# A change to a kernel

A Trainium2 kernel in raw Bass. Each change is traced through the code before it is run; then its result is given, and at the end why.

## The inputs

From the reference program:

~~~python
D_MODEL = 1024
BATCH = 1
SEQ = 512
DEPTH = 1
CHUNK = 64
SSD_HEADS = 16
SSD_HEAD_DIM = 64
SSD_INNER = SSD_HEADS * SSD_HEAD_DIM
SSD_GROUPS = 2
SSD_STATE = 128
SSD_CONV = 4
SSD_SCAN_CHUNK = CHUNK
CONV_DIM = SSD_INNER + 2 * SSD_GROUPS * SSD_STATE
SB_HEADS = 16
SB_HEAD_DIM = 64
SB_INNER = SB_HEADS * SB_HEAD_DIM
SB_BLOCK = 128
N_BRANCH = 2
IN_SIZES = (SSD_INNER, CONV_DIM, SSD_HEADS, SB_INNER, SB_INNER, SB_INNER, SB_INNER, N_BRANCH * D_MODEL)
IN_COLS = sum(IN_SIZES)
EPS = 1e-6
NSA_HEADS = 8
NSA_KV_GROUPS = 2
NSA_HEAD_DIM = 64
CMP_LEN = 32
CMP_STRIDE = 16
CMP_HIDDEN = 128
SLC_LEN = 64
N_SELECT = 16
WINDOW = 512
Q_BLOCK = 128
FORCE_SCORE = 1e4
HGRN_HEADS = 4
HGRN_KEY_DIM = 128
HGRN_VAL_DIM = 128
HGRN_CHUNK = 64
D_FF = -(-8 * D_MODEL // (3 * 256)) * 256
RMS_EPS = 1e-6
NSA_WIDTH = NSA_HEADS * NSA_HEAD_DIM
NSA_KV_WIDTH = NSA_KV_GROUPS * NSA_HEAD_DIM
HGRN_KEY_WIDTH = HGRN_HEADS * HGRN_KEY_DIM
HGRN_VAL_WIDTH = HGRN_HEADS * HGRN_VAL_DIM
def setup_inputs(seed=0):
    out = dict(first_inputs(seed))
    for name, value in second_inputs(seed + 1).items():
        if name != "x":
            out[name + "_2"] = value
    return out
def setup_inputs(seed=0):
    import zlib
    import numpy as np
    out = dict(_drawn_inputs(seed))
    spreads = {}
    factors = {'b_gate': 8.0,
     'd_skip': 2.67,
     'norm_mix_2': 6.008,
     'q_norm_2': 8.0,
     'k_norm_2': 8.0,
     'cmp_pos_k_2': 3.506,
     'hgrn_lb_logits_2': 3.363,
     'hgrn_o_norm_2': 8.0,
     'norm_ffn_2': 16.727,
     'cmp_pos_v_2': 6.54}
    for name, (base, spread) in spreads.items():
        noise = np.random.default_rng([zlib.crc32(name.encode()), seed]).standard_normal(out[name].shape)
        drawn = base * np.exp(spread * noise) if base else spread * noise
        out[name] = jnp.asarray(drawn.astype(out[name].dtype))
    for name, factor in factors.items():
        out[name] = (out[name] * factor).astype(out[name].dtype)
    return out
~~~

## The kernel

This version passes the check below. Parts that the changes do not touch are left out, as marked.

~~~python
from contextlib import ExitStack
import numpy as np
import concourse.bass as bass
from concourse import mybir
ALU = mybir.AluOpType
ACT = mybir.ActivationFunctionType
AX = mybir.AxisListType
F32 = mybir.dt.float32
F32R = mybir.dt.float32r
BF16 = mybir.dt.bfloat16
U8 = mybir.dt.uint8
P = 128
T = 512
D = 1024
NT = T // P
NK = D // P
EPS = 1e-6
NEG = -1e30
HD = 64
SCALE = HD ** -0.5
Z0, XBC0 = 0, 1024
DT0 = XBC0 + 1536
Q0 = DT0 + 16
K0, V0, ZS0, G0 = Q0 + 1024, Q0 + 2048, Q0 + 3072, Q0 + 4096
SH = 16
XC = 12
TAPS = 4
KC0 = 512
KS0, GL0, HQ0, HF0, HI0, HG0 = 768, 1280, 1304, 1816, 2328, 2840
NH = 8
NG = 2
NCMP = 31
CL, CS = 32, 16
HH = 4
DFF = 2816
FFP = ((0, 8), (8, 16), (16, 22))
LEVELS = 9
SLICES = 8
SB_LAG = 2
NSA_LAG = 2
UNITS = NH * NT
BLK = 2048
PIECE = 1024
def weave(*streams, weights=None):
    ends = [np.arange(1, len(s) + 1) for s in streams]
    if weights:
        ends[0] = np.cumsum(weights)
    keyed = [((ends[n][i] - 0.5) / ends[n][-1], n, i, x) for n, s in enumerate(streams) for i, x in enumerate(s)]
    return [x for *_, x in sorted(keyed, key=lambda k: k[:3])]
def plan():
    blocks, tiles, steps = [], [], []
    def tile(kind, i):
        tiles.append((kind, i))
        return len(tiles) - 1
    def feature(w, spans, kinds, srcs):
        gs = [tile(k, i) for k, i in kinds]
        n = len(blocks)
        parts = [(j, k) for j in range(2) for k in range(NK)]
        blocks.append(dict(w=w, form="feature", spans=spans, k0=0, kn=NK, tiles=gs, srcs=srcs, parts=parts, kb=0,
                           total=NK, closing=True))
        return [("gemm", n, s) for s in range(SLICES)]
    def token(w, col, kind, half, src, k0=0, kn=NK):
        gs = [tile(kind, (t, half)) for t in range(NT)]
        a = kn // 2
        out = []
        for j in range(2):
            n = len(blocks)
            parts = [(t, k) for t in range(NT) for k in range(a)]
            blocks.append(dict(w=w, form="token", spans=[(col, 512)], k0=k0 + j * a, kn=a, tiles=gs, srcs=[src] * 4,
                               parts=parts, kb=j * a, total=kn, closing=j == 1))
            out += [("gemm", n, s) for s in range(SLICES)]
        return out
    def turn(name, t, half):
        return ("turn", name, t, half, tile("turn", (name, t, half)))
    def normed(names, halves=(0, 1), gap=2):
        done = []
        stages = [(what, name) for name in names for what in ("norm", "apply")] + ([("turn", names[-1])] if halves else [])
        for row in range(gap * (NT - 1) + len(stages)):
            done.append([])
            for t in range(NT):
                if 0 <= row - gap * t < len(stages):
                    what, name = stages[row - gap * t]
                    done[-1] += [turn(name, t, h) for h in halves] if what == "turn" else [(what, name, t)]
        return done
    def last_block(steps_, rows_):
        out = [steps_[0]]
        for i, row in enumerate(rows_):
            out += steps_[i + 1:i + 2] + row
        return out + steps_[len(rows_) + 1:]
# ... lines 90 to 108 left out
    for half in range(2):
# ... lines 110 to 152 left out
        for half in range(2):
            steps += token("w_down", 512 * half, "down", (a, half), "B", k0=a, kn=e - a)
    return blocks, tiles, steps
def sliced(b, s):
    n = len(b["parts"])
    return b["parts"][s * n // SLICES:(s + 1) * n // SLICES]
def opened(b, s):
    return [b["tiles"][j] for j, k in sliced(b, s) if k == 0 and b["kb"] == 0]
def closed(b, s):
    return [b["tiles"][j] for j, k in sliced(b, s) if k == b["kn"] - 1 and b["closing"]]
BLOCKS, TILES, STEPS = plan()
NB = len(BLOCKS)
READER = {"dt_t": "S", "gates_t": "S", "xbc": "S", "dt": "V", "z": "V", "k": "S", "q": "S", "v": "S", "gate": "S", "y_ssd": "V",
# ... lines 166 to 169 left out
    def __init__(self, size):
        self.size, self.ends, self.count, self.at = size, [], {"V": 0, "S": 0}, {}
    def use(self, key, reader):
        self.count[reader] += 1
        self.at[key] = len(self.ends)
        self.ends.append((reader, self.count[reader]))
    def slot(self, key):
        return self.at[key] % self.size
    def before(self, key):
        i = self.at[key] - self.size
        return self.ends[i] if i >= 0 else None
# ... lines 181 to 204 left out
    bank, before = {}, {}
    groups = {"turn": (4, 6, 7), "dt": (7,), "level": (2, 3), "hout": (2, 3), "turn_qk": (2, 3), "hq": (0, 1), "hf": (0, 1)}
    uses, last = {}, {}
# ... lines 208 to 210 left out
        bank[g] = banks[i % len(banks)]
        before[g] = last.get(bank[g])
        last[bank[g]] = g
    return bank, before, {g: i + 1 for i, g in enumerate(done)}, end
def level_tile(h, n):
    return TILES.index(("level", (h, n)))
BANK, BEFORE, DONE, END = plan_tiles()
# ... lines 218 to 238 left out
AUX = plan_aux()
SIGMOID = {"z", "gate", "z_sb", "gate2", "hg", "hq", "hf", "ff_gate"}
CONSUMER = {"z": 0, "gate": 1, "z_sb": 0, "gate2": 1, "hg": 0, "hq": 0, "hf": 0, "ff_gate": 1}
SIG_TILES = sorted((g for g, (kind, _) in enumerate(TILES) if kind in SIGMOID), key=DONE.get)
FILLS = {"x": "A", "y": "B", "mix": "A", "hgrn": "B", "ffn": "A"}
ROWS = {"x": "norm_pre", "y": "ssd_norm", "mix": "norm_mix", "ffn": "norm_ffn"}
SQUARED = ("x", "y", "mix", "ffn")
SPLIT_TILES = {"z_sb": "B", "ff_up": "B"}
NORMS = [s[1:] for s in STEPS if s[0] == "norm"]
APPLIED = [s[1:] for s in STEPS if s[0] == "apply"]
# ... lines 249 to 251 left out
    order, need, last = [], {}, {}
    def done(key, dst, chunks, tokens=range(NT)):
        order.append(key)
        for k in chunks:
            for t in tokens:
                last[dst, t, k] = len(order)
# ... lines 258 to 274 left out
                    done(("tile", g), SPLIT_TILES[kind], [i if kind == "z_sb" else i[1]])
    return order, need
SPLITS, SPLIT_NEED = plan_splits()
PRODUCTS = [s for s in SPLITS if s[0] in ("tile", "merge")]
class Columns:
    def __init__(self, spans):
        self.spans, self.width = {}, 0
        for name, n in spans:
            self.spans[name] = slice(self.width, self.width + n)
            self.width += n
    def at(self, name):
        return self.spans[name]
CST = Columns([("ident", P), ("tri", P), ("ones", P)])
CSTB = Columns([("ident", P), ("strict", P), ("after", P)])
VEC = Columns([("b_gate", 16), ("conv_w", 48), ("conv_b", 12), ("dt_bias", 16), ("a_log", 16), ("d_skip", 16),
               ("q_norm", 1), ("k_norm", 3), ("lower", 8), ("half", 2)])
CST2 = Columns([("w2", 2 * HD), ("pos", CL), ("heads", 4), ("one", 64)])
CMASK0 = 572
ARENA = 22528
STAT = 700
BANK_LOGITS, BANK_WT, BANK_O = 4, 6, 7
LATE = min(n for n, b in enumerate(BLOCKS) if TILES[b["tiles"][0]][0] == "z_sb") + 1
LAST_DOWN = len(TILES) - 8
MERGE_AFTER = max(n for n, b in enumerate(BLOCKS) if b["w"] == "gate_sb")
TURNS = [s for s in SPLITS if s[0] in ("turn", "nsa")]
def block_of(kind):
    return min(n for n, b in enumerate(BLOCKS) if TILES[b["tiles"][0]][0] == kind)
def end_of(kind, i=None):
    ends = [END[g] for g, (k, j) in enumerate(TILES) if k == kind and i in (None, j)]
    return max(ends)
T_READY = [sum(s[0] == "tile" for s in PRODUCTS[:p + 1]) for p in range(len(PRODUCTS))]
def emit(nc, dram, spill, out):
    ctx = ExitStack()
    with ctx:
        def sb(name, shape, dt=F32):
            return ctx.enter_context(nc.sbuf_tensor(name, shape, dt))
        def sem(name):
            return ctx.enter_context(nc.semaphore(name))
        wraw = [sb(f"wraw{i}", [P, PIECE]) for i in range(2)]
        whi = [sb(f"whi{i}", [P, BLK], F32R) for i in range(2)]
        wlo = [sb(f"wlo{i}", [P, BLK], F32R) for i in range(2)]
        swraw = sb("swraw", [P, NK * 24])
        swhi = sb("swhi", [P, NK * 24], F32R)
        swlo = sb("swlo", [P, NK * 24], F32R)
        a_hi, a_lo = sb("a_hi", [P, NK, T], F32R), sb("a_lo", [P, NK, T], F32R)
        b_hi, b_lo = sb("b_hi", [P, NK, T], F32R), sb("b_lo", [P, NK, T], F32R)
        ACTS = {"A": (a_hi, a_lo), "B": (b_hi, b_lo)}
        cst = sb("cst", [P, CST.width])
        cstb = sb("cstb", [P, CSTB.width], BF16)
        vec = sb("vec", [P, VEC.width])
        zerob = sb("zerob", [P, 2], BF16)
        qz = sb("qz", [P, 2, T])
        stat = sb("stat", [P, STAT])
        arena = sb("arena", [P, ARENA])
        def mem(kb, shape):
            n = int(np.prod(shape))
            v = arena[:, int(kb * 256):int(kb * 256) + n]
            assert kb * 256 + n <= ARENA, (kb, shape)
            if len(shape) == 2:
                v = v.rearrange("p (a b) -> p a b", b=shape[1])
            if len(shape) == 3:
                v = v.rearrange("p (a b c) -> p a b c", b=shape[1], c=shape[2])
            return v
        used = [0]
        def small(n):
            used[0] += n
            assert used[0] <= STAT
            return stat[:, used[0] - n:used[0]]
        bank = [ctx.enter_context(nc.psum_tensor(f"bank{i}", [P, 512], F32)) for i in range(8)]
        ident = cst[:, CST.at("ident")]
# ... lines 345 to 352 left out
        after = cstb[:, CSTB.at("after")]
        def V(name, i=0, n=1):
            a = VEC.at(name).start
            return vec[:, a + i:a + i + n]
# ... lines 357 to 383 left out
        small_t = {"dt": mem(12, [T]), "gates": mem(10, [T])}
# ... lines 385 to 446 left out
        s_cst, s_ident = sem("s_constants"), sem("s_identity")
# ... lines 448 to 453 left out
        s_shi, s_slo = sem("s_small_hi"), sem("s_small_lo")
        s_blk, s_tile = sem("s_block_used"), sem("s_tile_summed")
        s_end = {"V": sem("s_tile_read_v"), "S": sem("s_tile_read_s")}
        s_split = sem("s_chunk_split")
# ... lines 458 to 461 left out
        s_auxend = {"V": sem("s_aux_read_v"), "S": sem("s_aux_read_s")}
# ... lines 463 to 486 left out
        def nsa_logits(u, b):
            kend = P * (u // NH + 1)
            if kend <= 256:
                return bank[BANK_LOGITS + u % 2][:, kend * b:kend * b + kend]
            return bank[BANK_LOGITS + b][:, 0:kend]
        def width(n):
            return BLOCKS[n]["kn"] * sum(c for _, c in BLOCKS[n]["spans"])
        def piece(n, i):
            return slice(PIECE * i, min(PIECE * i + PIECE, width(n)))
        def used_by_pe(n):
            if BLOCKS[n]["closing"]:
                return s_tile, DONE[BLOCKS[n]["tiles"][-1]]
            return s_blk, sum(not b["closing"] for b in BLOCKS[:n + 1])
        def ended(g):
            who, n = END[g]
            if who == "split":
                return s_split, SPLITS.index(n) + 1
            return s_end[who], n
        def sigmoid_ready(g):
            if READER[TILES[g][0]] == "S":
                return ended(g)
            return s_sg, sum(READER[TILES[x][0]] == "V" for x in SIG_TILES[:SIG_TILES.index(g) + 1])
        def end_sem(kind):
            who, n = end_of(kind)
            return s_end[who], n
        def norm_no(name, t):
            return APPLIED.index((name, t)) + 1
        def norm_cols(name, t):
            n = {"y": 2, "qk": 12, "kc": 2, "hgrn": 4}.get(name, 1)
            return n * t, n
        def tile_of(kind, i):
            return TILES.index((kind, i))
        block = ctx.enter_context(nc.Block())
        @block.sync
        def _(sp):
            by_token = lambda ap: ap.rearrange("(a p) d -> p a d", p=P)
            for t in range(NT):
# ... lines 524 to 526 left out
                sp.dma_start(xt[:, t, :], by_token(dram["x"])[:, t, :]).then_inc(s_x[t], 16)
            sp.dma_start(swraw[:, 0:NK * SH], dram["w_dt"]).then_inc(s_sw, 16)
            for n in range(NB):
                for i in range(2):
                    if n >= 1:
                        sp.wait_ge(s_lo, 2 * n + i - 1)
                    cols = piece(n, i)
                    sp.dma_start(wraw[i][:, 0:cols.stop - cols.start], dram["wblk"][n][:, cols]).then_inc(s_w[i], 16)
                if n == 1:
                    sp.dma_start(vec[:, :], dram["vec"]).then_inc(s_cst, 16)
                    sp.dma_start(cstb[:, :], dram["cstb"]).then_inc(s_cst, 16)
                if n == block_of("z") + 3:
                    sp.wait_ge(s_yd, 4 * NT)
# ... lines 540 to 548 left out
                if n == LATE + 4:
# ... lines 550 to 552 left out
                    sp.dma_start(stat[:, CMASK0:CMASK0 + P], dram["cmask"]).then_inc(s_late, 16)
                    sp.dma_start(swraw[:, :], dram["w_gates"]).then_inc(s_sw, 16)
                if n == block_of("kcv") + 1:
                    for t in range(NT):
# ... lines 557 to 567 left out
            for half in range(2):
                for t in range(NT):
                    sp.wait_ge(*ended(LAST_DOWN + 4 * half + t))
                    cols = slice(512 * half, 512 * half + 512)
                    sp.dma_start(by_token(out)[:, t, cols], x2[:, t, cols]).then_inc(s_out, 16)
            sp.wait_ge(s_out, 16 * 2 * NT)
        @block.tensor
        def _(pe):
            def mm(o, lhsT, rhs, start, stop, **kw):
                return nc.tensor.matmul(o, lhsT, rhs, start=start, stop=stop, **kw)
            def free_bank(g):
                if BEFORE[g] is not None:
                    pe.wait_ge(*ended(BEFORE[g]))
            def free_aux(key):
                if AUX.before(key):
                    who, n = AUX.before(key)
                    pe.wait_ge(s_auxend[who], n)
                return bank[4 + AUX.slot(key)]
            split = [0]
            def need_split(n):
                if n > split[0]:
                    pe.wait_ge(s_split, n)
                    split[0] = n
            def gemm(n, s):
# ... lines 592 to 618 left out
                if s == SLICES - 1 and not b["closing"]:
                    last.then_inc(s_blk, 1)
            def turn(name, t, half, g):
                src = {"x": xt, "y": xs, "mix": xn, "hgrn": mixt, "ffn": xn}[name]
                if (name, t, half) == ("x", 0, 0):
                    pe.wait_ge(s_ident, 16)
                pe.wait_ge(*((s_hg, t + 1) if name == "hgrn" else (s_norm, norm_no(name, t))))
                free_bank(g)
                c0 = 512 * half if name != "hgrn" else 0
                for i in range(4):
                    last = nc.tensor.transpose(bank[BANK[g]][:, P * i:P * i + P], src[:, t, c0 + P * i:c0 + P * i + P], ident)
                last.then_inc(s_tile, 1)
            def small_block(kind, g, cols):
                pe.wait_ge(s_slo, 1 if kind == "dt" else 2)
                need_split(SPLIT_NEED["small", kind])
                free_bank(g)
                ps = bank[BANK[g]][0:cols, :]
                for k in range(NK):
                    h, l = swhi[:, cols * k:cols * k + cols], swlo[:, cols * k:cols * k + cols]
                    for i, (w, a) in enumerate(((h, a_hi), (h, a_lo), (l, a_hi))):
                        last = mm(ps, w, a[:, k, :], k == 0 and i == 0, k == NK - 1 and i == 2)
                last.then_inc(s_tile, 1)
            def small_turn(kind, g, cols):
                pe.wait_ge(*end_sem(kind + "_t"))
                free_bank(g)
                for t in range(NT):
                    last = nc.tensor.transpose(bank[BANK[g]][:, cols * t:cols * t + cols],
                                               small_t[kind][0:cols, P * t:P * t + P], ident[0:cols, 0:cols])
                last.then_inc(s_tile, 1)
            def qkturn(i, g):
                pe.wait_ge(s_norm, norm_no("qk", NT - 1))
                free_bank(g)
                for t in range(NT):
                    src = qn_[:, t, i, :] if i < 4 else kst[:, t, P * (i - 4):P * (i - 4) + P]
                    last = nc.tensor.transpose(bank[BANK[g]][:, P * t:P * t + P], src, ident)
                last.then_inc(s_tile, 1)
            def positions():
                pe.wait_ge(s_late, 80)
                for b in range(2):
                    for j in range(CL // 2):
                        last = mm(bank[5][0:1, P * b:P * b + P], pos[:, b, j:j + 1], w1[b][:, j, :], j == 0, j == CL // 2 - 1)
                last.then_inc(s_pos, 1)
            def compress(i):
# ... lines 662 to 682 left out
                if i == 3:
                    pe.wait_ge(s_norm, norm_no("kc", 0))
                    nc.tensor.transpose(bank[4][:, 0:32], kcn[0:32, :], ident[0:32, 0:32]).then_inc(s_kct, 1)
            def cmp(qt, i):
                if i == 0:
# ... lines 688 to 707 left out
            def nsa(u):
# ... lines 709 to 743 left out
                if u < UNITS:
# ... lines 745 to 753 left out
                    if kend <= 256:
                        ps = bank[BANK_LOGITS + u % 2][:, 0:2 * kend].rearrange("p (a b) -> p a b", b=kend)
                        mm(ps, qT[rows_, r, P * qt:P * qt + P], kT[rows_, :, 0:kend], True, False)
                        mm(ps[:, :, kend - P:kend], identb, after.unsqueeze(1).to_broadcast([P, 2, P]), False, True)                            .then_inc(s_nqk, 2)
                    else:
                        for b in range(2):
                            ps = nsa_logits(u, b)
                            mm(ps, qT[rows_, r, P * qt:P * qt + P], kT[rows_, b, 0:kend], True, False)
                            mm(ps[:, kend - P:kend], identb, after, False, True).then_inc(s_nqk, 1)
                if 0 <= w < UNITS:
                    summed(w, 0)
# ... lines 765 to 807 left out
            def xturn(c):
                pe.wait_ge(s_cx, c + 1)
                ps = free_aux(("xturn", c))
                src = cx[:, c % 2, :] if c < 8 else bct[:, c - 8, :]
                for t in range(NT):
                    last = nc.tensor.transpose(ps[:, P * t:P * t + P], src[:, P * t:P * t + P], ident)
                last.then_inc(s_aux, 1)
            def ssd_decay():
                pe.wait_ge(s_dt, 1)
                ps = free_aux("decay")
                mm(ps[:, 0:64], tri, adt, True, True)
                mm(ps[:, 64:128], ones, adt, True, True).then_inc(s_aux, 1)
            def ssd(c, part):
                ts = slice(P * c, P * c + P)
                def y_diag(j):
                    pe.wait_ge(s_attn, 4 * c + j + 1)
                    if j == 0:
                        pe.wait_ge(s_xd, 2 * c + 1)
                        if c >= 1:
                            pe.wait_ge(s_y, c)
                    for i in range(4):
                        h = 4 * j + i
                        last = mm(bank[6 + j // 2][:, (h % 8) * HD:(h % 8) * HD + HD], ee[:, j % 2, i, :],
                                  xdt[:, c % 2, h * HD:h * HD + HD], True, True)
                    last.then_inc(s_yd, 1)
# ... lines 833 to 838 left out
                if part < 4:
                    pe.wait_ge(s_cst, 32)
                    ps = free_aux(("decay", c, part))
                    mm(ps[:, :], identb, after.unsqueeze(1).to_broadcast([P, 4, P]), True, False)
                    n = 4 * c + part
                    pe.wait_ge(s_tri, n + 1)
                    mm(ps[:, :], ones_r, b_hi[:, n % 4, :], False, False)
                    mm(ps[:, :], ones_r, b_lo[:, n % 4, :], False, True).then_inc(s_aux, 1)
                    if part >= 1:
                        y_diag(part - 1)
                if part == 4:
                    if c > 0:
                        pe.wait_ge(s_st, 2 * c)
                        for g in range(2):
                            ps = free_aux(("y_off", c, g))
                            mm(ps[:, :], bct[:, 2 + g, ts], state[:, g, :], True, True).then_inc(s_aux, 1)
                    y_diag(3)
                    if c < NT - 1:
# ... lines 857 to 861 left out
            def stick(u):
                if u < SH * NT:
# ... lines 864 to 873 left out
                    mm(ps[:, 0:kend], qz[:, h % 2, P * qt:P * qt + P], kf[:, h // 2, 0:kend], True, False)
                    mm(ps[:, kend - P:kend], identb, strict, False, True).then_inc(s_qk, 1)
                v = u - SB_LAG
                if 0 <= v < SH * NT:
# ... lines 878 to 926 left out
        def _(act):
            A = nc.scalar.activation
            chain = [0]
            def link(ins):
                chain[0] += 1
                ins.then_inc(s_ac, 1)
                act.wait_ge(s_ac, chain[0])
            def round_weights(n, i):
                if n >= NB:
                    return
                act.wait_ge(s_w[i], 16 * (n + 1))
                if n >= 2 and i == 0:
                    act.wait_ge(*used_by_pe(n - 2))
                cols = piece(n, i)
                A(whi[n % 2][:, cols], wraw[i][:, 0:cols.stop - cols.start], ACT.Copy).then_inc(s_hi, 1)
            def round_small(kind):
                cols = NK * (SH if kind == "dt" else 24)
                act.wait_ge(s_sw, 16 if kind == "dt" else 32)
                if kind == "gates":
                    act.wait_ge(s_tile, DONE[tile_of("dt", 0)])
                A(swhi[:, 0:cols], swraw[:, 0:cols], ACT.Copy).then_inc(s_shi, 1)
            def sigmoid(g, kind, i):
                k = SIG_TILES.index(g)
                if k >= 2:
                    o = SIG_TILES[k - 2]
                    act.wait_ge(*ended(o + CONSUMER[TILES[o][0]]))
                bias = 0.0
                if kind in ("gate", "gate2"):
                    bias = V("b_gate", i + (8 if kind == "gate2" else 0))
                ins = A(sgt[:, k % 2, :], bank[BANK[g]][:, :], ACT.Sigmoid, bias=bias)
                ins.then_inc(s_end["S"] if READER[kind] == "S" else s_sg, 1)
            def conv_sigmoid(i):
                act.wait_ge(s_conv, i + 1)
                if i >= 2:
                    act.wait_ge(s_cx, i - 1)
                A(csig[:, i % 2, :], cacc[:, i % 2, :], ACT.Sigmoid).then_inc(s_csig, 1)
            def tile(g):
                kind, i = TILES[g]
                ps = bank[BANK[g]]
                if kind in ("dt", "y_ssd", "y_sb", "out2", "down"):
                    return
                act.wait_ge(s_tile, DONE[g])
                if kind == "xbc":
                    if i >= 2:
                        act.wait_ge(s_conv, i - 1)
                    A(craw[:, i % 2, :], ps[:, :], ACT.Copy).then_inc(s_end["S"], 1)
                    if i >= 1:
                        conv_sigmoid(i - 1)
                    if i == XC - 1:
                        conv_sigmoid(i)
                if kind in SIGMOID:
                    if kind == "z" and i == (0, 0):
                        act.wait_ge(s_y, NT)
                    sigmoid(g, kind, i)
                if kind in ("z_sb", "ff_up"):
                    p = PRODUCTS.index(("tile", g))
                    act.wait_ge(s_t, T_READY[p])
                    c = i if kind == "z_sb" else i[1]
                    A(b_hi[:, c, :], tt[:, p % 2, :], ACT.Copy).then_inc(s_tround, 1)
                if kind == "kv":
                    src = ps[:, :].rearrange("p (a b c) -> p a b c", b=2, c=P)
                    pair = lambda ap: ap.rearrange("p (a b) -> p a b", b=P)
                    A(pair(kst[:, i[0], :]), src[:, :, 0, :], ACT.Copy)
                    A(pair(vst[:, i[0], :]), src[:, :, 1, :], ACT.Copy).then_inc(s_end["S"], 1)
                if kind == "qn":
                    A(qt_[:, i[0], :], ps[:, :], ACT.Copy).then_inc(s_end["S"], 1)
                if kind == "kcv":
                    A(kcf[:, i, :], ps[:, :], ACT.Copy).then_inc(s_end["S"], 1)
                    if i == 1:
                        act.wait_ge(*ended(g))
                        for g_ in range(NG):
                            for later in range(2):
                                act.dma_start(kc2[HD * later:HD * later + HD, :, g_, 0:T - later],
                                              kcf[HD * g_:HD * g_ + HD, :, later:T]).then_inc(s_kc2, 16)
                if kind == "hi":
                    A(hit[:, i[0], :], ps[:, :], ACT.Copy).then_inc(s_end["S"], 1)
                if kind == "k":
                    A(kf[:, i, :], ps[:, :], ACT.Copy).then_inc(s_end["S"], 1)
                if kind == "q":
                    A(qf[:, i, :], ps[:, :], ACT.Copy).then_inc(s_end["S"], 1)
                if kind == "v":
                    t, half = i
                    A(vt[:, t, 512 * half:512 * half + 512], ps[:, :], ACT.Copy).then_inc(s_end["S"], 1)
                if kind == "out1":
                    t, half = i
                    A(oraw[:, t, 512 * half:512 * half + 512], ps[:, :], ACT.Copy)
                    if i == (0, 0):
                        act.wait_ge(s_mg, NK)
                    link(A(sgt[:, 0, :], ps[:, :], ACT.Square, accum_out=sso[:, 2 * t + half:2 * t + half + 1]))
                    act.sem_inc(s_end["S"], 1)
            def root(name, t):
                act.wait_ge(s_rec, NORMS.index((name, t)) + 1)
                a, n = norm_cols(name, t)
                r = nss[name][0:32 if name == "kc" else P, a:a + n]
                A(r, r, ACT.Sqrt).then_inc(s_rt, 1)
            def norm(name, t):
# ... lines 1023 to 1036 left out
                elif name in SQUARED:
                    A(junk[:, t, :], src[:, t, :], ACT.Square, accum_out=nss[name][:, t:t + 1]).then_inc(s_ss, 1)
            def turn(name, t, half, g):
                act.wait_ge(s_tile, DONE[g])
                A(ACTS[FILLS[name]][0][:, 4 * half:4 * half + 4, P * t:P * t + P],
                  bank[BANK[g]][:, :].rearrange("p (a b) -> p a b", b=P), ACT.Copy).then_inc(s_round, 1)
            def stick(u):
                if u < SH * NT:
# ... lines 1045 to 1055 left out
                if 0 <= v < SH * NT:
                    kend = P * (v % NT + 1)
                    act.wait_ge(s_tr, v + 1)
                    if v >= 2:
                        act.wait_ge(s_pv, v - 1)
                    A(sb_wT[:, v % 2, 0:kend], bank[BANK_WT][:, 0:kend], ACT.Copy).then_inc(s_wT, 1)
            def dt_part(i):
                if i == 1:
                    act.wait_ge(s_dte, 1)
                    A(t64[1], t64[1], ACT.Exp).then_inc(s_ex, 1)
                    A(aexp, V("a_log", 0, SH), ACT.Exp).then_inc(s_ex, 1)
                if i == 2:
                    act.wait_ge(s_dte, 2)
                    A(t64[1], t64[1], ACT.Ln).then_inc(s_ex, 1)
            def small_gates(g):
                act.wait_ge(s_tile, DONE[g])
                A(gl, bank[BANK[g]][:, 0:96], ACT.Sigmoid).then_inc(s_end["S"], 1)
            def compress(i):
                if i == 0:
                    act.wait_ge(s_hidz, 1)
                    act.wait_ge(s_hid, 1)
                    for b in range(2):
                        A(hid[:, b, :, 0:NCMP], bank[4][:, 64 * b:64 * b + 64].rearrange("p (a b) -> p a b", b=32)[:, :, 0:NCMP],
                          ACT.Gelu_apprx_tanh).then_inc(s_gelu, 1)
                if i == 1:
                    root("kc", 0)
                if i == 3:
                    act.wait_ge(s_kct, 1)
                    A(kcT, bank[4][:, 0:32], ACT.Copy, scale=V("k_norm", 0)).then_inc(s_kcr, 1)
            def cmp(qt, i):
                if i == 0:
                    act.wait_ge(s_cs, qt + 1)
                    A(cs_[qt % 2][:, :, :], cs_[qt % 2][:, :, :], ACT.Exp).then_inc(s_ce, 1)
                if i == 2:
                    act.wait_ge(s_ctr, qt + 1)
                    A(cpT[:, qt, :, :], bank[5][:, 0:256].rearrange("p (a b) -> p a b", b=P), ACT.Copy).then_inc(s_cpt, 1)
            def nsa(u):
                def read_turned(v, b):
                    kend = P * (v // NH + 1)
                    if kend <= 256 and b == 0:
                        return
                    act.wait_ge(s_ntr, 2 * v + b + 1)
                    if v >= 1:
                        act.wait_ge(s_npv, 2 * v + b - 1)
                    if kend <= 256:
                        A(npT[:, :, 0:kend], bank[BANK_WT][:, 0:2 * kend].rearrange("p (a b) -> p a b", b=kend), ACT.Copy)                            .then_inc(s_npt, 2)
                    else:
                        A(npT[:, b, 0:kend], bank[BANK_WT][:, 0:kend], ACT.Copy).then_inc(s_npt, 1)
                v, w = u - NSA_LAG, u - NSA_LAG - 1
                if 0 <= v < UNITS:
# ... lines 1106 to 1114 left out
                if 0 <= v < UNITS:
                    read_turned(v, 1)
                if w >= 0 and w % NH == NH - 1:
                    qt = w // NH
                    act.wait_ge(s_npv, 2 * w + 2)
                    A(b_hi[:, 0:4, P * qt:P * qt + P], bank[BANK_O][:, :].rearrange("p (a b) -> p a b", b=P), ACT.Copy)\
                        .then_inc(s_round, 1)
            for s in STEPS:
                if s == ("apply", "x", NT - 1):
                    round_small("dt")
                if s[0] == "small":
                    if s[1] == "dt":
                        for i in range(2):
                            round_weights(0, i)
                    act.wait_ge(s_tile, DONE[s[2]])
                    cols = SH if s[1] == "dt" else 24
                    if s[1] == "gates":
                        act.wait_ge(s_hlb, 1)
                        A(lbs, lbs, ACT.Sigmoid).then_inc(s_hlb, 1)
                        act.wait_ge(s_norm, norm_no("qk", NT - 1))
                    A(small_t[s[1]][0:cols, :], bank[BANK[s[2]]][0:cols, :], ACT.Copy).then_inc(s_end["S"], 1)
                if s[0] == "dt":
                    dt_part(s[1])
                if s[0] == "smallturn" and s[1] == "gates":
                    small_gates(s[2])
                if s[0] == "apply":
                    root(*s[1:])
                if s[0] == "pos":
                    round_small("gates")
                    act.wait_ge(s_pos, 1)
                    A(posr[0:1, :], bank[5][0:1, 0:2 * P], ACT.Copy).then_inc(s_posr, 1)
                if s[0] == "qkturn":
                    i, g = s[1:]
                    act.wait_ge(s_tile, DONE[g])
                    dst = qT[:, i, :] if i < 4 else kT[:, i - 4, :]
                    A(dst, bank[BANK[g]][:, :], ACT.Copy,
                      scale=V("q_norm") if i < 4 else V("k_norm", i - 3)).then_inc(s_end["S"], 1)
                if s[0] == "compress":
                    compress(s[1])
# ... lines 1154 to 1196 left out
                if s[0] == "merge":
                    c = s[1]
                    if c == 0:
                        act.wait_ge(*used_by_pe(MERGE_AFTER))
                        act.wait_ge(s_mg, NK)
                    A(a_hi[:, c, :], mg[:, c, :], ACT.Copy).then_inc(s_tround, 1)
        @block.vector
        def _(dve):
# ... lines 1205 to 1207 left out
            def link(ins):
                chain[0] += 1
                ins.then_inc(s_vc, 1)
                dve.wait_ge(s_vc, chain[0])
            def mark(ins):
                chain[0] += 1
                ins.then_inc(s_vc, 1)
                return chain[0]
            def rest_of_weights(n, i):
                if n >= NB:
                    return
                dve.wait_ge(s_hi, 2 * n + i + 1)
                cols = piece(n, i)
                v.tensor_tensor(wlo[n % 2][:, cols], wraw[i][:, 0:cols.stop - cols.start], f32(whi[n % 2][:, cols]),
                                ALU.subtract).then_inc(s_lo, 1)
            def rest_of_small(kind):
                dve.wait_ge(s_shi, 1 if kind == "dt" else 2)
                cols = NK * (SH if kind == "dt" else 24)
                v.tensor_tensor(swlo[:, 0:cols], swraw[:, 0:cols], f32(swhi[:, 0:cols]), ALU.subtract).then_inc(s_slo, 1)
            def conv(i, g):
                dve.wait_ge(*ended(g))
                if i == 0:
                    dve.wait_ge(s_cst, 32)
                if i >= 2:
                    dve.wait_ge(s_cx, i - 1)
                acc, x_ = cacc[:, i % 2, :], craw[:, i % 2, :]
                link(v.tensor_scalar(acc, x_, V("conv_w", 4 * i + 3), V("conv_b", i), ALU.mult, ALU.add))
                for j in (1, 2, 3):
                    ins = v.scalar_tensor_tensor(acc[:, j:T], x_[:, 0:T - j], V("conv_w", 4 * i + 3 - j),
                                                 acc[:, j:T], ALU.mult, ALU.add)
                    if j < 3:
                        link(ins)
                ins.then_inc(s_conv, 1)
            def silu(i):
                dve.wait_ge(s_csig, i + 1)
                if 2 <= i < 8:
                    dve.wait_ge(s_aux, AUX.at[("xturn", i - 2)] + 1)
                dst = cx[:, i % 2, :] if i < 8 else bct[:, i - 8, :]
                v.tensor_tensor(dst, cacc[:, i % 2, :], csig[:, i % 2, :], ALU.mult).then_inc(s_cx, 1)
            def tile(g):
# ... lines 1248 to 1255 left out
                if kind == "z":
# ... lines 1257 to 1261 left out
                    v.tensor_tensor(y, y, sg, ALU.mult).then_inc(s_yz, 1)
                    dve.wait_ge(s_yz, 4 * half + t + 1)
                    dve.sem_inc(s_end["V"], 1)
                if kind in ("y_ssd", "y_sb"):
# ... lines 1266 to 1270 left out
                        v.tensor_tensor(mg[:, i, :], ps[:, :], sg, ALU.mult).then_inc(s_end["V"], 1)
# ... lines 1272 to 1275 left out
                        dve.sem_inc(s_end["V"], 1)
# ... lines 1277 to 1279 left out
                    dve.sem_inc(s_end["V"], 1)
# ... lines 1281 to 1295 left out
                    dve.sem_inc(s_end["V"], 1)
# ... lines 1297 to 1306 left out
                    v.tensor_tensor(x, x, ps[:, :], ALU.add).then_inc(s_end["V"], 1)
# ... lines 1308 to 1311 left out
                    dve.sem_inc(s_end["V"], 1)
                if kind == "ff_up":
# ... lines 1314 to 1318 left out
                    dve.sem_inc(s_end["V"], 1)
                    dve.wait_ge(s_tround, p + 1)
                    v.tensor_tensor(b_lo[:, i[1], :], tt[:, p % 2, :], f32(b_hi[:, i[1], :]), ALU.subtract).then_inc(s_split, 1)
                if kind == "z_sb":
                    k = SIG_TILES.index(g)
# ... lines 1324 to 1331 left out
                    dve.sem_inc(s_end["V"], 1)
                    dve.wait_ge(s_tround, p + 1)
                    v.tensor_tensor(b_lo[:, i, :], tt[:, p % 2, :], f32(b_hi[:, i, :]), ALU.subtract).then_inc(s_split, 1)
            def norm(name, t):
                a, n = norm_cols(name, t)
# ... lines 1337 to 1396 left out
            def split_turned(s, dst, chunks, t, bank_):
                ts = slice(P * t, P * t + P)
                hi, lo = ACTS[dst]
                dve.wait_ge(s_round, TURNS.index(s) + 1)
                v.tensor_tensor(lo[:, chunks, ts], bank_[:, :].rearrange("p (a b) -> p a b", b=P), f32(hi[:, chunks, ts]),
                                ALU.subtract).then_inc(s_split, 1)
            def lower_bound():
                dve.wait_ge(s_hlb, 2)
                link(v.tensor_scalar(lbn, lbs, -1.0, 1.0, ALU.mult, ALU.add))
# ... lines 1406 to 1420 left out
            def cmp(qt, i):
# ... lines 1422 to 1425 left out
                if i == 0:
# ... lines 1427 to 1434 left out
                    link(v.tensor_reduce(mx, n3, AX.X, ALU.max))
                    v.tensor_tensor(n3, n3, mx.unsqueeze(2).to_broadcast([P, NH, NCMP]), ALU.subtract).then_inc(s_cs, 1)
                if i == 1:
                    dve.wait_ge(s_ce, qt + 1)
# ... lines 1439 to 1533 left out
                    dve.sem_inc(s_end["V"], 1)
# ... lines 1535 to 1544 left out
            def dt_end():
                dve.wait_ge(s_ex, 3)
                link(v.tensor_tensor(dt_, t64[0], t64[1], ALU.add))
                v.scalar_tensor_tensor(adt.rearrange("p (a b) -> p a b", b=SH), dt_.rearrange("p (a b) -> p a b", b=SH),
                                       -1.0, aexp.unsqueeze(1).to_broadcast([P, NT, SH]), ALU.mult, ALU.mult).then_inc(s_dt, 1)
                dve.wait_ge(s_dt, 1)
                link(v.tensor_copy(adt_hi, adt))
                v.tensor_copy(ones_r, ones)
                link(v.tensor_tensor(adt_lo, adt, f32(adt_hi), ALU.subtract))
                dve.sem_inc(s_dt, 1)
            def ssd_decay():
                dve.wait_ge(s_aux, AUX.at["decay"] + 1)
                ps = bank[4 + AUX.slot("decay")]
                v.tensor_copy(t64[0], ps[:, 0:64])
                link(v.tensor_copy(t64[1], ps[:, 64:128]))
                v.tensor_scalar(acs_n, t64[0], -1.0, None, ALU.mult)
                link(v.tensor_tensor(t64[2], t64[1], t64[0], ALU.subtract))
                dve.sem_inc(s_auxend["V"], 1)
                dve.sem_inc(s_dte, 1)
                dve.wait_ge(s_ex, 4)
                v.tensor_tensor(dtend, dtend, dt_, ALU.mult).then_inc(s_dt, 1)
# ... lines 1566 to 1570 left out
                    dve.sem_inc(s_auxend["V"], 1)
# ... lines 1572 to 1582 left out
                            dve.sem_inc(s_auxend["V"], 1)
# ... lines 1584 to 1606 left out
                            dve.sem_inc(s_auxend["V"], 1)
# ... lines 1608 to 1630 left out
            for s in STEPS:
# ... lines 1632 to 1644 left out
                if s[0] == "pos":
                    v.tensor_scalar(V("q_norm"), V("q_norm"), SCALE, None, ALU.mult)
                    v.tensor_tensor(lbs, V("lower", 0, 4), V("lower", 4, 4), ALU.subtract).then_inc(s_hlb, 1)
                    rest_of_small("gates")
                if s[0] == "small":
# ... lines 1650 to 1672 left out
                if s[0] == "merge":
                    c = s[1]
                    dve.wait_ge(s_tround, PRODUCTS.index(s) + 1)
                    v.tensor_tensor(a_lo[:, c, :], mg[:, c, :], f32(a_hi[:, c, :]), ALU.subtract).then_inc(s_split, 1)
        @block.gpsimd
        def _(pool):
            g_ = nc.gpsimd
            h16 = lambda ap: ap.rearrange("p (a b) -> p a b", b=HD)
            def decays(n):
                if n == 0:
                    pool.wait_ge(s_dt, 2)
                if n >= 4:
                    pool.wait_ge(s_aux, AUX.at[("decay", (n - 4) // 4, (n - 4) % 4)] + 1)
                for part_, a_ in ((b_hi, adt_hi), (b_lo, adt_lo)):
                    last = g_.tensor_tensor(part_[:, n % 4, :].rearrange("p (a b) -> p a b", b=P),
                                            tri.unsqueeze(1).to_broadcast([P, 4, P]),
                                            f32(a_[:, 4 * n:4 * n + 4]).unsqueeze(2).to_broadcast([P, 4, P]), ALU.mult)
                last.then_inc(s_tri, 1)
            def pad_query(h):
                if h >= 2:
                    pool.wait_ge(s_qk, NT * (h - 1))
                g_.tensor_scalar(qz[:, h % 2, :], qf[:, h // 2, :], V("half", h % 2), None, ALU.mult).then_inc(s_qz, 1)
            for s in STEPS:
                if s[0] == "ssd_decay":
# ... lines 1697 to 1734 left out
def lay_out(x, norm_pre, w_in, b_gate, conv_w, conv_b, dt_bias, a_log, d_skip, ssd_norm, w_ssd_proj, w_sb_proj,
# ... lines 1736 to 1741 left out
        src = w[b["w"]]
        parts = []
        for i, (c0, cn) in enumerate(b["spans"]):
            m = src[min(i, len(src) - 1)]
            parts.append(m[P * b["k0"]:P * (b["k0"] + b["kn"]), c0:c0 + cn].reshape(b["kn"], P, cn))
        joined = np.concatenate(parts, axis=2).transpose(1, 0, 2).reshape(P, -1)
        blk[n, :, :joined.shape[1]] = joined
    cols = lambda a: a.reshape(-1, P).T
    rows = lambda a: np.broadcast_to(a.reshape(1, -1), (P, a.size))
    vec = np.empty((P, VEC.width), x.dtype)
    conv = conv_w[0].reshape(TAPS, XC, P).transpose(2, 1, 0).reshape(P, XC * TAPS)
    for name, v in dict(b_gate=cols(b_gate[0]), conv_w=conv, conv_b=cols(conv_b[0]),
                        dt_bias=rows(dt_bias[0]), a_log=rows(a_log[0]),
                        d_skip=rows(d_skip[0]),
                        q_norm=np.tile(q_norm_2[0].reshape(HD, 1), (2, 1)), k_norm=np.tile(k_norm_2[0].T, (2, 1)), half=np.arange(P)[:, None] // HD == np.arange(2)[None, :],
                        lower=np.concatenate([cols(hgrn_lb_logits_2[0]), cols(hgrn_lb_logits_2[1])], axis=1)).items():
        vec[:, VEC.at(name)] = v
    cst = np.empty((P, CST.width), np.float32)
    i, j = np.arange(P)[:, None], np.arange(P)[None, :]
    cst[:, CST.at("ident")] = i == j
    cst[:, CST.at("tri")] = i <= j
    cst[:, CST.at("ones")] = 1.0
    bf = mybir.dt.np(BF16)
    cstb = np.empty((P, CSTB.width), bf)
    cstb[:, CSTB.at("ident")] = i == j
    cstb[:, CSTB.at("strict")] = np.where(j < i, 0.0, NEG)
    cstb[:, CSTB.at("after")] = np.where(i <= j, 0.0, NEG)
    small = lambda m, c0, n: m[:, c0:c0 + n].reshape(NK, P, n).transpose(1, 0, 2).reshape(P, NK * n)
    w1 = lambda m: m[0].reshape(CL // 2, P, P).transpose(1, 0, 2).reshape(P, CL // 2 * P)
    cst2 = np.zeros((P, CST2.width), x.dtype)
    cst2[:, CST2.at("w2")] = np.concatenate([cmp_k_w2_2[0], cmp_v_w2_2[0]], axis=1)
# ... lines 1773 to 1791 left out
def kernel(**inputs):
    import concourse.bacc as bacc
    from concourse.bass_utils import run_bass_kernel_spmd
    nc = bacc.Bacc("TRN2", target_bir_lowering=False, num_devices=1)
    arrays = {name: np.ascontiguousarray(a) for name, a in lay_out(**inputs).items()}
    dram = {name: nc.dram_tensor("in_" + name, a.shape, mybir.dt.from_np(a.dtype), kind="ExternalInput").ap()
            for name, a in arrays.items()}
    out = nc.dram_tensor("out", (T, D), F32, kind="ExternalOutput").ap()
    spill = nc.dram_tensor("spill", (T, D), F32).ap()
    emit(nc, dram, spill, out)
    r = run_bass_kernel_spmd(nc, [{"in_" + name: a for name, a in arrays.items()}], core_ids=[0])
    return r.results[0]["out"].reshape(1, T, D)
~~~

## The check

Each version is built for the chip and then run in the instruction-level simulator with its race detector on. The run must end, and the outputs must be finite and agree with the reference within bounds. A version can fail by a data race, a semaphore race, a deadlock, NaN or inf, wrong values, a read of memory that it has not written, or a refusal by the build. The simulator fills memory that was never written with NaN and refuses most reads of bytes that still belong to an earlier tile.

## Change 1, to the kernel above

~~~diff
--- before.py
+++ after.py
@@ -287,7 +287,8 @@
 CST = Columns([("ident", P), ("tri", P), ("ones", P)])
 CSTB = Columns([("ident", P), ("strict", P), ("after", P)])
 VEC = Columns([("b_gate", 16), ("conv_w", 48), ("conv_b", 12), ("dt_bias", 16), ("a_log", 16), ("d_skip", 16),
-               ("q_norm", 1), ("k_norm", 3), ("lower", 8), ("half", 2)])
+               ("q_norm", 1), ("k_norm", 3), ("lower", 8), ("half", 2),
+               ("fold_dt", SH), ("fold_gates", 24)])
 CST2 = Columns([("w2", 2 * HD), ("pos", CL), ("heads", 4), ("one", 64)])
 CMASK0 = 572
 ARENA = 22528
@@ -314,8 +315,9 @@
         whi = [sb(f"whi{i}", [P, BLK], F32R) for i in range(2)]
         wlo = [sb(f"wlo{i}", [P, BLK], F32R) for i in range(2)]
         swraw = sb("swraw", [P, NK * 24])
-        swhi = sb("swhi", [P, NK * 24], F32R)
-        swlo = sb("swlo", [P, NK * 24], F32R)
+        sw2 = sb("sw2", [P, NK * 48], F32R)
+        halves_of_small = lambda cols: sw2[:, 0:2 * NK * cols].rearrange("p (a b c) -> p a b c", b=2, c=cols)
+        small_by_chunk = lambda cols: swraw[:, 0:NK * cols].rearrange("p (a c) -> p a c", c=cols)
         a_hi, a_lo = sb("a_hi", [P, NK, T], F32R), sb("a_lo", [P, NK, T], F32R)
         b_hi, b_lo = sb("b_hi", [P, NK, T], F32R), sb("b_lo", [P, NK, T], F32R)
         ACTS = {"A": (a_hi, a_lo), "B": (b_hi, b_lo)}
@@ -632,18 +634,18 @@
                 pe.wait_ge(s_slo, 1 if kind == "dt" else 2)
                 need_split(SPLIT_NEED["small", kind])
                 free_bank(g)
-                ps = bank[BANK[g]][0:cols, :]
+                ps = bank[BANK[g]][0:2 * cols, :]
                 for k in range(NK):
-                    h, l = swhi[:, cols * k:cols * k + cols], swlo[:, cols * k:cols * k + cols]
-                    for i, (w, a) in enumerate(((h, a_hi), (h, a_lo), (l, a_hi))):
-                        last = mm(ps, w, a[:, k, :], k == 0 and i == 0, k == NK - 1 and i == 2)
+                    w = sw2[:, 2 * cols * k:2 * cols * k + 2 * cols]
+                    for i, a in enumerate((a_hi, a_lo)):
+                        last = mm(ps, w, a[:, k, :], k == 0 and i == 0, k == NK - 1 and i == 1)
                 last.then_inc(s_tile, 1)
             def small_turn(kind, g, cols):
                 pe.wait_ge(*end_sem(kind + "_t"))
                 free_bank(g)
                 for t in range(NT):
-                    last = nc.tensor.transpose(bank[BANK[g]][:, cols * t:cols * t + cols],
-                                               small_t[kind][0:cols, P * t:P * t + P], ident[0:cols, 0:cols])
+                    last = mm(bank[BANK[g]][:, cols * t:cols * t + cols], small_t[kind][0:2 * cols, P * t:P * t + P],
+                              V("fold_" + kind, 0, cols)[0:2 * cols, :], True, True)
                 last.then_inc(s_tile, 1)
             def qkturn(i, g):
                 pe.wait_ge(s_norm, norm_no("qk", NT - 1))
@@ -944,7 +946,8 @@
                 act.wait_ge(s_sw, 16 if kind == "dt" else 32)
                 if kind == "gates":
                     act.wait_ge(s_tile, DONE[tile_of("dt", 0)])
-                A(swhi[:, 0:cols], swraw[:, 0:cols], ACT.Copy).then_inc(s_shi, 1)
+                cols //= NK
+                A(halves_of_small(cols)[:, :, 0, :], small_by_chunk(cols), ACT.Copy).then_inc(s_shi, 1)
             def sigmoid(g, kind, i):
                 k = SIG_TILES.index(g)
                 if k >= 2:
@@ -1127,7 +1130,7 @@
                         for i in range(2):
                             round_weights(0, i)
                     act.wait_ge(s_tile, DONE[s[2]])
-                    cols = SH if s[1] == "dt" else 24
+                    cols = 2 * SH if s[1] == "dt" else 48
                     if s[1] == "gates":
                         act.wait_ge(s_hlb, 1)
                         A(lbs, lbs, ACT.Sigmoid).then_inc(s_hlb, 1)
@@ -1222,8 +1225,9 @@
                                 ALU.subtract).then_inc(s_lo, 1)
             def rest_of_small(kind):
                 dve.wait_ge(s_shi, 1 if kind == "dt" else 2)
-                cols = NK * (SH if kind == "dt" else 24)
-                v.tensor_tensor(swlo[:, 0:cols], swraw[:, 0:cols], f32(swhi[:, 0:cols]), ALU.subtract).then_inc(s_slo, 1)
+                cols = SH if kind == "dt" else 24
+                v.tensor_tensor(halves_of_small(cols)[:, :, 1, :], small_by_chunk(cols), f32(halves_of_small(cols)[:, :, 0, :]),
+                                ALU.subtract).then_inc(s_slo, 1)
             def conv(i, g):
                 dve.wait_ge(*ended(g))
                 if i == 0:
@@ -1754,6 +1758,8 @@
                         dt_bias=rows(dt_bias[0]), a_log=rows(a_log[0]),
                         d_skip=rows(d_skip[0]),
                         q_norm=np.tile(q_norm_2[0].reshape(HD, 1), (2, 1)), k_norm=np.tile(k_norm_2[0].T, (2, 1)), half=np.arange(P)[:, None] // HD == np.arange(2)[None, :],
+                        fold_dt=(np.arange(P)[:, None] % SH == np.arange(SH)[None, :]),
+                        fold_gates=(np.arange(P)[:, None] % 24 == np.arange(24)[None, :]),
                         lower=np.concatenate([cols(hgrn_lb_logits_2[0]), cols(hgrn_lb_logits_2[1])], axis=1)).items():
         vec[:, VEC.at(name)] = v
     cst = np.empty((P, CST.width), np.float32)
~~~

### Trace

1. The hunks in order.
 - `VEC` gains `fold_dt` (16 columns) and `fold_gates` (24 columns).
 - `swhi` and `swlo` become one `sw2 [P, 384]` F32R, with two view helpers.
 - `small_block` takes 2·cols stationary columns, 2·cols PSUM rows and two products per chunk. `small_turn` becomes a matmul against the fold columns of `vec`.
 - ACT's `round_small` writes half 0 of `sw2`.
 - ACT's copy into `small_t` takes 32 or 48 rows.
 - DVE's `rest_of_small` writes half 1.
 - `lay_out` fills the fold columns.

2. Space. `vec` had 16+48+12+16+16+16+1+3+8+2 = 138 columns and now has 178, so 712 B instead of 552. `sw2` takes 384·4 = 1536 B, exactly the old 2·768 B. The printed tensors sum as follows:
 - wraw 8192, whi 16384, wlo 16384, swraw 768, sw2 1536
 - a 32768, b 32768
 - cst 1536, cstb 768, vec 712, zerob 4
 - qz 4096, stat 2800, arena 90112
 
 The total is 208828 B. The Trainium skill's SBUF page leaves about 208 KiB after the descriptor scratch. That leaves about 4,000 B, and the growth is 160 B. Any tensors in the left-out lines are unseen, but among the printed ones there is room.

3. Layout of `sw2`. `halves_of_small(16)` views columns 0:256 as (8, 2, 16). Chunk k half 0 sits at 32k..32k+15 and half 1 at 32k+16..32k+31. PE reads `sw2[:, 2*cols*k:2*cols*k+2*cols]`: 0:32 for k=0, 128:160 for k=4, 224:256 for k=7. For gates, k=7 gives 336:384, the end of the tensor. The source view of `swraw` is (8, cols), and `small` lays it out with `.reshape(P, NK * n)` chunk by chunk. Indices agree.

4. Does any half reach PE unwritten? In `round_small`, `cols` is 128 or 192, then `cols //= NK` gives 16 or 24. ACT writes all eight half-0 runs and increments `s_shi`. DVE waits `s_shi` at 1 or 2, writes all eight half-1 runs and increments `s_slo`. PE waits `s_slo` at 1 or 2. Every byte is written first, and both writers store F32R, as the F32R matmul operand had before.

5. Reuse for gates: the new layout makes ACT's gate half 0 overlap bytes that DVE wrote for dt (columns 16..23, for example). ACT waits `s_tile, DONE[tile_of("dt", 0)]`. That dt tile comes from `small_turn`, which waits for ACT's copy of dt_t, which waits for PE's `small_block`, which waited `s_slo >= 1`. So DVE's dt writes and PE's dt reads are complete before the overwrite.

6. The sums. Rows 0..cols-1 of the bank collect h·a_hi + h·a_lo. Rows cols..2cols-1 collect l·a_hi + l·a_lo. The group starts at k=0, i=0 and stops at k=7, i=1, with 16 matmuls. After folding, the total is the old one plus the small term l·a_lo, which is closer to the exact product. Values cannot suffer from this.

7. The PSUM rows and the copy. ACT now reads `bank[...][0:32, :]` or `[0:48, :]`, all written by that group. `small_t` is `mem(12, [T])` and `mem(10, [T])`, each taken over all 128 partitions of the arena, so rows 16..47 belong to the same allotment. `s_end["S"]` is incremented once as before. Other arena users over the same columns would already collide on rows 0..15, unless an unseen one uses only higher rows.

8. The fold. `small_t[kind][0:2*cols, 128t:128t+128]` is stationary, K = 32 or 48 and M = 128. The moving operand `V("fold_dt", 0, 16)[0:32, :]` has a 1 at row r, column r % 16. Output [128, 16] at column 16t equals row c plus row c+16 of the source, transposed. For gates, rows 0..47 against modulo 24 give the same shape at 24t, ending at 96, which matches `bank[BANK[g]][:, 0:96]`. Both operands are plain fp32 in SBUF starting at partition 0, so they agree in dtype and partitions. The `lay_out` assignment converts booleans into `vec` with shapes (128, 16) and (128, 24), which match the spans.

9. Four matmuls with start=True write one bank. The PSUM page says `first_mm` clears the bits and not the data of the bank. None of the four outputs is added to later, so columns written at t=0 survive t=3. The one increment sits on the last, and the TensorE page has matmuls completing in program order.

10. The new read: who orders the load of `vec` before PE's dt fold? `vec` is loaded at `n == 1` with `.then_inc(s_cst, 16)`, after SP has waited `s_lo >= 2`. `small_turn` waits `end_sem(kind + "_t")` and `free_bank(g)` and has no `s_cst` wait. PE's visible `pe.wait_ge(s_cst, 32)` is in `ssd`, later. The old transpose read `ident`, covered by `s_ident`. ACT's dt copy follows `round_weights(0, i)`, which does not wait for `vec`. So the direct waits of `small_turn` alone do not cover the load.

11. Could earlier PE waits cover it? DVE's `conv(0)` waits `s_cst, 32` before it increments `s_conv`. ACT's xbc tile 2 waits `s_conv >= 1` before its copy increments `s_end["S"]`. Any PE wait for a bank freed by xbc tile 2 or later therefore follows the load, and so does `xturn`, which waits `s_cx`. A weight wait on `s_lo` whose DVE instruction stands after `conv(0)` does the same. If the dt turn stands that late in `STEPS`, it is covered.

12. The place of ("smallturn", "dt") lies in the left-out part of `plan`, and `gemm` is partly left out. One printed hint: DVE must read `V("dt_bias")` for dt, ACT reads `V("a_log")` only after `s_dte`, and the printed DVE wait on `s_cst` stands in `conv(0)`. That suggests the dt chain follows at least the first conv. The hint does not fix where PE is, so the question stays open as a possible race, and a read of NaN-filled `vec` would be its other form.

13. The gates fold follows `positions`, `round_small("gates")` and the qk norms, long after PE's `s_cst` wait in `ssd`. DVE's scaling of `V("q_norm")` touches a different column of `vec` than the fold columns, so the reads do not overlap.

14. Weighing. Layout, sums, shapes, space and reuse are sound. The riskiest new access is PE's read of `fold_dt`. It would be closed indirectly by `dve.wait_ge(s_cst, 32)` in `conv` through a later PE wait, provided that the dt turn is placed after the first xbc blocks. The forecast is a pass, with a data race on `vec` as the chief alternative.

Verdict before the run: it passes the check (chance of passing: 60 in 100).

### Result

The version failed with a data race.

~~~text
RaceCondition: Single-core race (core 0)
READ(vec) without proper synchronization with prior op WRITE(vec) that updates s_constants to 16, but this READ only waited on s_constants >= 0. The prior op is SDMA packets on HWDGE queue of SP (qSPDynamicHW) engines 0,1,2,3,4,5,6,7,8,9,10,11,12,13,14,15 (#11 on engine 0).
Prior Instruction I-65 :  SP DMACopy out=[dt.float32@vec_set:[[178, 128], [1, 178]]] in=[dt.float32@in_vec_set:[[178, 128], [1, 178]]] queue=qSPDynamicHW mode=Copy oob_is_err=True cce_op=AluOpType.bypass single_packet=False ant_dge_precooked=True  update:S[s_constants]+=16
Current Instruction I-613 :  PE Matmult wait:S[s_chunk_split]>=6 out=[dt.float32@bank7_set:[[512, 128], [1, 16]]] in=[dt.float32@vec_set+138:[[178, 32], [1, 16]], dt.float32@arena_set+3072:[[22528, 32], [1, 128]]] start_tensor_calc=True stop_tensor_calc=True tile_size=(32, 128) tile_position=(0, 0) 
~~~

## Trying a fix

Step 10 found it: PE's `I-613` reads `vec` from column 138, `fold_dt`, with `s_constants` known only as 0, while SP's `I-65` raises it to 16. `small_turn` must wait for 32, because the later `cstb` load adds another 16.

~~~diff
--- before.py
+++ after.py
@@ -642,4 +642,5 @@
                 last.then_inc(s_tile, 1)
             def small_turn(kind, g, cols):
+                pe.wait_ge(s_cst, 32)
                 pe.wait_ge(*end_sem(kind + "_t"))
                 free_bank(g)
~~~

The wait counts both loads in full, so every fold read follows them; `fold_gates` gets the same guard. The new risk is deadlock: SP issues `vec` after `s_lo` reaches 2, so DVE must finish block 0's weights before it waits for the dt turn. ACT rounds them in its `small` step, and DVE's left-out counterpart likely does too. A second hidden fault, in unseen users of the extra arena rows, is less likely. Chance of passing: 86 in 100.

The patched version passed the check.

The run confirms that the wait orders the load of `vec` before the fold, and that SP's loads are reached without a deadlock; the patched version was not run on a chip. The patch cures the fault and keeps the whole change. What it gives up is that PE's dt turn now waits for `cstb` as well, which it does not read. That DVE's counterpart stands early enough was a guess at left-out lines, and the pass bears it out.

## Why change 1 failed

The rule is that a reader of what SP's DMA loads, on whichever engine it runs, must be ordered after the load's completion, by its own wait or through a chain of waits. With two DMAs in flight at once on one semaphore, as here, a wait on it must be for the sum of both, since a 16 could mix increments of the two. Before the change the transpose read `ident` from `cst`, after PE's `pe.wait_ge(s_ident, 16)` in its first x turn; `vec` had no such wait on PE that early.

The Trainium skill's DMA page makes the full completion count the ordering available to a reader. On a chip nothing would hold the matmul back; where it came before the load, stale columns would give wrong dt values (not run).

The trace in hindsight. Step 10 found the load, the reader and the missing wait, and step 12 kept it open. Step 14 then forecast a pass on the proviso "that the dt turn is placed after the first xbc blocks", which no printed line supports. Step 12's hint assumed that DVE's first `s_cst` wait is the one in `conv(0)`, although DVE's dt lines are left out; even if true it would order DVE, not PE. The printed code leaned the other way: ACT runs `round_weights(0, i)` for the first block inside `if s[1] == "dt":`, before copying that tile, so the dt block likely precedes the first gemm block, and the fold needs only that copy and a free bank. By step 13's account the gates fold comes after PE's wait in `ssd`, so the patched version's wait should add no order there. In step 2 the listed sizes recount to 208828 B as stated, below the about 208 KiB it was compared with, and the build reached the simulator, so space did not decide.

To carry over. When an operand moves to another constant tensor, find the reading engine's own earlier wait on that tensor's load, or a chain of waits whose every link is printed; a wait seen on a different engine is no cover by itself.
